# A change to a kernel

A Trainium2 kernel in raw Bass. Each change is traced through the code before it is run; then its result is given, and at the end why.

## The inputs

From the reference program:

~~~python
D_MODEL = 1024
BATCH = 1
SEQ = 512
DEPTH = 2
DEC_BATCH = 8
DEC_SEQ = 16
PAST_LEN = 512
CHUNK = 64
WINDOW = 128
N_WIN_CHUNKS = WINDOW // CHUNK
HEAD_DIM = 64
HEADS_A = 8
KV_HEADS_A = 2
GROUP = HEADS_A // KV_HEADS_A
SWA_SCALE = HEAD_DIM ** -0.5
HEADS_B = 8
Q_LORA = 384
KV_LORA = 128
NOPE_DIM = 64
ROPE_DIM = 32
V_DIM = 64
MLA_SCALE = (NOPE_DIM + ROPE_DIM) ** -0.5
ROPE_THETA = 10000.0
Q_BLOCK = 128
IN_SPLITS = (HEADS_A * HEAD_DIM, KV_HEADS_A * HEAD_DIM, KV_HEADS_A * HEAD_DIM, Q_LORA, KV_LORA, ROPE_DIM)
IN_W = sum(IN_SPLITS)
NUM_BUCKETS = 32
MAX_DIST = 128
D_FF = 2816
CONV_W = 3
ALPHA = (2 * DEPTH) ** 0.25
BETA = (8 * DEPTH) ** -0.25
LN_EPS = 1e-5
RMS_EPS = 1e-6
kernel_name = 'hybrid_swa_mla_convglu_stream_step'
f32 = jnp.float32
_drawn_inputs = setup_inputs
def setup_inputs(seed: int = 0) -> dict:
    key = jax.random.key(seed)
    ks = iter(jax.random.split(key, 32))
    def nrm(shape, scale):
        return jax.random.normal(next(ks), shape, f32) * scale
    L = DEPTH
    return {
        'x_prompt': nrm((BATCH, SEQ, D_MODEL), 1.0),
        'x_sample': nrm((DEC_BATCH, DEC_SEQ, D_MODEL), 1.0),
        'cache_swa_k': nrm((L, DEC_BATCH, WINDOW, KV_HEADS_A, HEAD_DIM), 1.0),
        'cache_swa_v': nrm((L, DEC_BATCH, WINDOW, KV_HEADS_A, HEAD_DIM), 1.0),
        'cache_mla_ckv': nrm((L, DEC_BATCH, PAST_LEN, KV_LORA), 1.0),
        'cache_mla_krope': nrm((L, DEC_BATCH, PAST_LEN, ROPE_DIM), 1.0),
        'state_conv': nrm((L, DEC_BATCH, CONV_W - 1, D_FF), 1.0),
        'rel_bias': nrm((NUM_BUCKETS, HEADS_A), 0.5),
        'w_in': nrm((L, D_MODEL, IN_W), D_MODEL ** -0.5),
        'attn_sinks': nrm((L, HEADS_A), 1.0),
        'q_norm': 1.0 + nrm((L, Q_LORA), 0.02),
        'w_uq': nrm((L, Q_LORA, HEADS_B, NOPE_DIM + ROPE_DIM), Q_LORA ** -0.5),
        'kv_norm': 1.0 + nrm((L, KV_LORA), 0.02),
        'w_uk': nrm((L, KV_LORA, HEADS_B, NOPE_DIM), KV_LORA ** -0.5),
        'w_uv': nrm((L, KV_LORA, HEADS_B, V_DIM), KV_LORA ** -0.5),
        'w_proj_a': nrm((L, HEADS_A * HEAD_DIM, D_MODEL), (HEADS_A * HEAD_DIM) ** -0.5),
        'w_proj_b': nrm((L, HEADS_B * V_DIM, D_MODEL), (HEADS_B * V_DIM) ** -0.5),
        'w_gate': nrm((L, D_MODEL, 2 * D_MODEL), D_MODEL ** -0.5),
        'b_gate': nrm((L, 2 * D_MODEL), 0.02),
        'w_out': nrm((L, D_MODEL, D_MODEL), D_MODEL ** -0.5 * BETA),
        'ln1_g': 1.0 + nrm((L, D_MODEL), 0.02),
        'ln1_b': nrm((L, D_MODEL), 0.02),
        'w_up': nrm((L, D_MODEL, 2 * D_FF), D_MODEL ** -0.5),
        'conv_w': nrm((L, CONV_W, D_FF), CONV_W ** -0.5),
        'conv_b': nrm((L, D_FF), 0.02),
        'w_down': nrm((L, D_FF, D_MODEL), D_FF ** -0.5 * BETA),
        'ln2_g': 1.0 + nrm((L, D_MODEL), 0.02),
        'ln2_b': nrm((L, D_MODEL), 0.02),
    }
def setup_inputs(seed=0):
    import zlib
    import numpy as np
    out = dict(_drawn_inputs(seed))
    spreads = {}
    factors = {'cache_mla_ckv': 2.826,
     'cache_mla_krope': 5.388,
     'rel_bias': 3.221,
     'attn_sinks': 8.0,
     'q_norm': 8.0,
     'kv_norm': 2.977,
     'b_gate': 8.0,
     'conv_b': 8.0}
    for name, (base, spread) in spreads.items():
        noise = np.random.default_rng([zlib.crc32(name.encode()), seed]).standard_normal(out[name].shape)
        drawn = base * np.exp(spread * noise) if base else spread * noise
        out[name] = __import__('jax').numpy.asarray(drawn.astype(out[name].dtype))
    for name, factor in factors.items():
        out[name] = (out[name] * factor).astype(out[name].dtype)
    return out
~~~

## The kernel

This version passes the check below. Parts that the changes do not touch are left out, as marked.

~~~python
from contextlib import ExitStack
import numpy as np
import concourse.bass as bass
from concourse import mybir
F32 = mybir.dt.float32
F32R = mybir.dt.float32r
ALU = mybir.AluOpType
ACT = mybir.ActivationFunctionType
AX = mybir.AxisListType.X
P = 128
DEPTH, D, SEQ, NREQ, TDEC, PAST, CHUNK, WINDOW = 2, 1024, 512, 8, 16, 512, 64, 128
TS = NREQ * TDEC
T = SEQ + TS
HT = T // 2
KD = D // P
# ... lines 16 to 21 left out
F1, F2 = 12, 10
BUCKETS = 32
ALPHA = (2 * DEPTH) ** 0.25
SWA_SCALE = HD ** -0.5
MLA_SCALE = (NOPE + ROPE) ** -0.5
LN_EPS, RMS_EPS = 1e-5, 1e-6
# ... lines 28 to 31 left out
BKEYS = PAST + TDEC
REL = 2 * P + WINDOW
# ... lines 34 to 40 stand in the diff
S_GP = S_UQ + 2
S_OUT = S_GP + 2 * KD
S_UP1 = S_OUT + 4
S_DN1 = S_UP1 + F1
S_UP2 = S_DN1 + KD
S_DN2 = S_UP2 + F2
assert NS == S_DN2 + KD and NS % 2 == 0
J_CQ, J_CKV, J_KR, J_QA0, J_SCQ, J_SCKV, J_QA2, J_KA, J_VA = 0, 3, 4, 5, 7, 8, 9, 11, 12
J_NOPE, J_ROPE, J_LAT, J_TOK = 13, 17, 21, 29
# ... lines 50 to 67 stand in the diff
V_QN = V_G1 + 4 * KD
V_KVN = V_QN + KQ
NV = V_KVN + 1
UNITS = [("Ap", i, g) for i in range(NB) for g in range(GROUPS)] + [("As", r, 0) for r in range(NREQ)]
# ... lines 72 to 76 left out
NU = len(UNITS)
BS_UNIT = [u for u, x in enumerate(UNITS) if x[0] == "Bs"]
AS_LAST = max(u for u, x in enumerate(UNITS) if x[0] == "As")
def build(nc, inp, out):
    ctx = ExitStack()
    with ctx:
        def sb(name, shape, dt=F32):
            return ctx.enter_context(nc.sbuf_tensor(name, shape, dt))
        x_hi = sb("x_hi", [P, KD, T], F32R)
        x_lo = sb("x_lo", [P, KD, T], F32R)
        w_raw = sb("w_raw", [P, 2, 2048])
        w_hi = sb("w_hi", [P, 2, 2048], F32R)
        w_lo = sb("w_lo", [P, 2, 2048], F32R)
        ident = sb("ident", [P, P])
        ones = sb("ones", [P, P])
        mask_q = sb("mask_q", [P, P])
        vec = sb("vec", [P, NV])
# ... lines 94 to 108 left out
        def place(name, at, shape, dt=F32):
            size = int(np.prod(shape[1:]))
            used[0] = max(used[0], at + size)
            with ExitStack() as s:
                if at:
                    s.enter_context(nc.sbuf_tensor("below_" + name, [P, at], F32))
                return s.enter_context(nc.sbuf_tensor(name, shape, dt))
# ... lines 116 to 164 left out
        h_hi = place("h_hi", 0, [P, KD, T], F32R)
        h_lo = place("h_lo", KD * T, [P, KD, T], F32R)
        ya_hi = place("ya_hi", 16 * T, [P, 4, T], F32R)
        ya_lo = place("ya_lo", 20 * T, [P, 4, T], F32R)
        yb_hi = place("yb_hi", 24 * T, [P, 4, T], F32R)
        yb_lo = place("yb_lo", 28 * T, [P, 4, T], F32R)
        gate_a = place("gate_a", 32 * T, [P, T])
        gate_b = place("gate_b", 33 * T, [P, T])
        mix_a = place("mix_a", 34 * T, [P, T])
# ... lines 174 to 181 stand in the diff
        f_ext = place("f_ext", 12 * T, [P, EXT + 2])
# ... lines 183 to 185 left out
        hf_lo = place("hf_lo", 24 * T, [P, F1, T], F32R)
# ... lines 187 to 192 left out
        def sem(name):
            return ctx.enter_context(nc.semaphore(name))
        raw_loaded = [sem("raw_loaded0"), sem("raw_loaded1")]
        raw_free, whi_ready, wlo_ready = sem("raw_free"), sem("whi_ready"), sem("wlo_ready")
        job_done, job_taken = sem("job_done"), sem("job_taken")
# ... lines 198 to 204 stand in the diff
            sem("sq_ready"), sem("rms_std"), sem("cq_scaled"), sem("cq_hi_ready"), sem("cq_lo_ready"))
        ckv_ready, kr_ready, qr_ready = sem("ckv_ready"), sem("kr_ready"), sem("qr_ready")
        bs_loaded = sem("bs_loaded")
        scores_done, peak_ready, exp_ready, probs_ready = (
            sem("scores_done"), sem("peak_ready"), sem("exp_ready"), sem("probs_ready"))
        turned, turned_act, turned_dve, out_done, out_taken = (
# ... lines 211 to 223 stand in the diff
        dve_chain = sem("dve_chain")
# ... lines 225 to 227 left out
        def halves(ap):
            return ap.rearrange("p (a n) -> p a n", a=2)
        def pair(n, parts=slice(0, P)):
            k = 2 * (n % 4)
            return ps[parts, k:k + 2, 0:HT]
        def flat(bank, n, parts=slice(0, P)):
            return ps[parts, bank:bank + 2, :].rearrange("p a n -> p (a n)")[:, 0:n]
        def settle(eng):
            eng.sem_inc(settled, 1)
# ... lines 237 to 253 left out
        def row(t, j):
            if isinstance(j, int):
                return t[:, j, :]
            return t[:, bass.ds(j, 1), :].rearrange("p a n -> p (a n)")
        def row4(t, j):
            if isinstance(j, int):
                return t[:, j]
            return t[:, bass.ds(j, 1)].rearrange("p a r n -> p (a r) n")
# ... lines 262 to 267 stand in the diff
            sp.dma_start(mask_q[:], inp["mask_q"]).then_inc(init_loaded, 16)
            sp.dma_start(rel_sb[:], inp["rel_bias"]).then_inc(init_loaded, 16)
            sp.dma_start(hot_sb[:], inp["hot"]).then_inc(init_loaded, 16)
# ... lines 271 to 278 left out
            with sp.Fori(0, DEPTH) as layer:
# ... lines 280 to 286 stand in the diff
                def load_loop(s0, n, per):
                    settle(sp)
                    with sp.Fori(0, n) as i:
# ... lines 290 to 297 stand in the diff
                sp.dma_start(cos_t[:], inp["cos"]).then_inc(par_loaded, 16)
                sp.dma_start(sin_t[:], inp["sin"]).then_inc(par_loaded, 16)
# ... lines 300 to 347 left out
                load_loop(S_OUT, 2, 2)
                load_loop(S_UP1, F1 // 2, 2)
# ... lines 350 to 355 stand in the diff
            sp.wait_ge(y_ready, KD)
            sp.dma_start(out["y_t"], res[:]).then_inc(stored, 16)
            sp.wait_ge(stored, 16 * (DEPTH * N_STORE + 1))
# ... lines 359 to 406 stand in the diff
                    A(cq_sq[:, k, :], src, ACT.Square).then_inc(sq_ready, 1)
# ... lines 408 to 445 left out
                def turned_half(u):
                    kind, i, g = UNITS[u]
                    b = u % 2
                    act.wait_ge(turned, layer * NU + u + 1)
                    if u >= 2:
# ... lines 451 to 460 stand in the diff
                        act.wait_ge(out_taken, layer * NU + NU)
                    A(ya_hi[:, k, :], y_a[:, k, :], ACT.Copy).then_inc(ya_hi_ready, 1)
                for k in range(4):
                    job(J_UV + k)
                    A(halves(yb_hi[:, k, :]), pair(J_UV + k), ACT.Copy).then_inc(yb_hi_ready, 1)
                def mix(j, ahead):
                    act.wait_ge(job_taken, layer * NJ + J_GP + 4 * j + 1)
# ... lines 468 to 501 stand in the diff
                    a = pair(job0)
                    A(f_ext[:, 2:2 + HT], a[:, 0, :], ACT.Copy)
# ... lines 504 to 517 left out
                def feed_half(f0, nf, s0, job0, after):
# ... lines 519 to 521 left out
                    for k in range(2):
                        feed(f0 + nf - 2 + k, k, nf - 2 + k, job0 + 2 * k, job0, lambda k: high(after + k))
                def down_half(s0, after):
# ... lines 525 to 539 stand in the diff
            def link(ins):
                chained[0] += 1
                ins.then_inc(dve_chain, 1)
                dve.wait_ge(dve_chain, chained[0])
# ... lines 544 to 546 left out
            TT, TSC, STT = dve.tensor_tensor, dve.tensor_scalar, dve.scalar_tensor_tensor
            dve.sem_inc(job_taken, 1)
            dve.sem_inc(layer_done, 1)
# ... lines 550 to 557 stand in the diff
                restart()
                def job(n):
                    dve.wait_ge(job_done, layer * NJ + JC + n + 1)
# ... lines 561 to 691 left out
                    dve.tensor_copy(to, src).then_inc(out_taken, 1)
# ... lines 693 to 708 stand in the diff
                for k in range(4):
                    dve.wait_ge(yb_hi_ready, layer * 4 + k + 1)
                    TT(halves(yb_lo[:, k, :]), pair(J_UV + k), halves(yb_hi[:, k, :].bitcast(F32)), ALU.subtract
# ... lines 712 to 721 stand in the diff
                    TT(mix_a[:], mix_a[:], mix_b[:], ALU.add).then_inc(mixed, 1)
# ... lines 723 to 725 left out
                def residual(n, k, j, n_loop):
                    dve.wait_ge(job_done, layer * NJ + JC + n_loop + j + 1)
                    r = row(res, j)
                    STT(halves(r), halves(row(x_hi, j).bitcast(F32)), ALPHA, pair(n + k), ALU.mult, ALU.add
# ... lines 730 to 759 stand in the diff
                    dve.wait_ge(ext_ready, layer * NF + j + 1)
                    dve.sem_inc(job_taken, 1)
# ... lines 762 to 785 left out
                settle(dve)
                with dve.Fori(0, 2) as i:
# ... lines 788 to 818 stand in the diff
                    if n >= 4:
                        pe.wait_ge(job_taken, layer * NJ + (n - 3 + 1) + i * per)
                    else:
                        pe.wait_ge(job_taken, layer * NJ + 1)
                def dense(n, s, tile0, tiles, hi, lo, k0=0, m=P, i=0, jper=0, sper=0, last=False, first=False):
                    start_job(n, False, i, jper)
                    if first:
                        pe.wait_ge(whi_ready, layer * NS + (s + 1) + i * sper)
                        pe.wait_ge(wlo_ready, layer * NS + (s + 1) + i * sper)
                    out_ = pair(n, slice(0, m))
                    for t in range(tiles):
                        k = k0 + t
                        c = (tile0 + t) * m
                        wh, wl = w_hi[:, s % 2, c:c + m], w_lo[:, s % 2, c:c + m]
                        for x, w in ((hi, wh), (lo, wh), (hi, wl)):
                            for a in range(2):
                                ins = MM(out_[:, a, :], w, x[:, k, a * HT:(a + 1) * HT],
                                         start=t == 0 and w is wh and x is hi, stop=t == tiles - 1 and w is wl)
                    ins.then_inc(job_done, 1)
                def full(n, lhs, rhs, first=True, last=True, out_=None):
                    out_ = pair(n) if out_ is None else out_
# ... lines 840 to 851 stand in the diff
                for n, tiles in ((J_SCQ, range(KQ)), (J_SCKV, [KQ])):
# ... lines 853 to 983 left out
                pe.wait_ge(job_taken, layer * NJ + J_UV + 1)
                pe.wait_ge(kr_ready, layer + 1)
# ... lines 986 to 998 stand in the diff
                    start_job(n, False)
                    for hh in range(2):
# ... lines 1001 to 1003 left out
                        MM(to[:, 0, :], lhs, q_lat[:, h, 0:HT], start=True, stop=True)
                        MM(to[:, 1, 0:SEQ - HT], lhs, q_lat[:, h, HT:SEQ], start=True, stop=True)
# ... lines 1006 to 1044 stand in the diff
                            dense(job0 + 2 * k + 1, s0 + k, KD, KD, x_hi, x_lo, last=True, **g)
                def down_half(s0, job0, nf):
                    settle(pe)
# ... lines 1048 to 1063 stand in the diff
def slabs_of(w_in, w_uq, w_gate, w_proj_a, w_proj_b, w_out, w_up, w_down):
    ar = np.arange
# ... lines 1066 to 1075 left out
    def slab(*parts):
        x = np.concatenate(parts, 1)
        out.append(np.concatenate([x, np.zeros((P, 2048 - x.shape[1]), x.dtype)], 1))
# ... lines 1079 to 1082 left out
    slab(*[tiles_of(rope[:, 4 * k:4 * k + 4][:, :, e].reshape(QL, P), ar(P))
           for k in range(2) for e in (ar(ROPE), swap)])
# ... lines 1085 to 1092 stand in the diff
        for j in range(f0, f1):
# ... lines 1094 to 1126 left out
def kernel(x_prompt, x_sample, cache_swa_k, cache_swa_v, cache_mla_ckv, cache_mla_krope, state_conv,
# ... lines 1128 to 1132 left out
    L = range(DEPTH)
# ... lines 1134 to 1140 left out
    arrays = constants() | {
# ... lines 1142 to 1148 stand in the diff
        "uv": n(w_uv).reshape(DEPTH, P, HEADS * VD),
# ... lines 1150 to 1159 left out
    inp = {k[3:]: nc.dram_tensor(k, v.shape, mybir.dt.from_np(v.dtype), kind="ExternalInput").ap()
           for k, v in arrays.items()}
    out = {k: nc.dram_tensor("out_" + k, v, F32, kind="ExternalOutput").ap() for k, v in OUTS.items()}
# ... lines 1163 to 1178 left out
~~~

## The check

Each version is built for the chip and then run in the instruction-level simulator with its race detector on. The run must end, and the outputs must be finite and agree with the reference within bounds. A version can fail by a data race, a semaphore race, a deadlock, NaN or inf, wrong values, a read of memory that it has not written, or a refusal by the build. The simulator fills memory that was never written with NaN and refuses most reads of bytes that still belong to an earlier tile.

## Change 1, to the kernel above

~~~diff
--- before.py
+++ after.py
@@ -34,7 +34,7 @@
 PITCH = HEADS * REL
 Z_W = [2048, 2048, 1024, 2048, 2048, 2048]
 UQ_W = [1536, 1536]
-GP_W = [2048, 1024]
+GP_W = [(KD + KD // 2) * P] * 2
 SLAB_W = (Z_W + UQ_W + GP_W * KD + [2048] * 4 + [2048] * F1 + [F1 * P] * KD + [2048] * F2 + [F2 * P] * KD)
 NS = len(SLAB_W)
 S_Z, S_UQ = 0, 6
@@ -50,18 +50,19 @@
 J_UV = 33
 J_GP = J_UV + 4
 J_OUT = J_GP + 4 * KD
-J_LN1 = J_OUT + KD
-J_UP1 = J_LN1 + 2
+J_UP1 = J_OUT + KD + 3
 J_DN1 = J_UP1 + 2 * F1
 J_UP2 = J_DN1 + KD
 J_DN2 = J_UP2 + 2 * F2
-J_LN2 = J_DN2 + KD
-NJ = J_LN2 + 2
+NJ = J_DN2 + KD + 3
 JC = 3
+def before_norm(job0, k):
+    return job0 + k + (k >= 2)
+J_SHIFT, J_SUM, J_SQUARES = 2, KD + 1, KD + 2
 LAST_JOB = ([1, 3, 4, 6, 10, 12, J_NOPE + 3, J_ROPE + 3] + [J_GP + 2 * k + 1 for k in range(2 * KD)]
-            + [J_OUT + 2 * k + 1 for k in range(4)] + [J_UP1 + 2 * k + 1 for k in range(F1)]
+            + [before_norm(J_OUT, 2 * k + 1) for k in range(4)] + [J_UP1 + 2 * k + 1 for k in range(F1)]
             + [J_DN1 + k for k in range(KD)] + [J_UP2 + 2 * k + 1 for k in range(F2)]
-            + [J_DN2 + k for k in range(KD)])
+            + [before_norm(J_DN2, k) for k in range(KD)])
 V_CW, V_CB, V_BG = 0, CW * NF, (CW + 1) * NF
 V_G1 = V_BG + 2 * KD
 V_B1, V_G2, V_B2 = V_G1 + KD, V_G1 + 2 * KD, V_G1 + 3 * KD
@@ -174,8 +175,11 @@
         mix_b = place("mix_b", 35 * T, [P, T])
         x_in = place("x_in", 16 * T, [P, KD, T])
         res = place("res", 16 * T, [P, KD, T])
-        sq = place("sq", 36 * T, [P, 2, T])
-        std = place("std", 38 * T, [P, T])
+        mean = place("mean", 34 * T, [P, T])
+        sum_d = place("sum_d", 35 * T, [P, T])
+        sum_sq = place("sum_sq", 36 * T, [P, T])
+        std = place("std", 36 * T, [P, T])
+        sq = place("sq", 37 * T, [P, 2, T])
         hf_hi = place("hf_hi", 0, [P, F1, T], F32R)
         EXT = 2 + SEQ + NREQ * (TDEC + 2)
         NC_ = EXT - 2
@@ -198,7 +202,6 @@
         init_loaded, init_done = sem("init_loaded"), sem("init_done")
         table_done, table_stored, bias_loaded = sem("table_done"), sem("table_stored"), sem("bias_loaded")
         bias_tab, bias_masked = sem("bias_tab"), sem("bias_masked")
-        x_hi_ready, x_lo_ready = sem("x_hi_ready"), sem("x_lo_ready")
         par_loaded = sem("par_loaded")
         sinks_ready = sem("sinks_ready")
         sq_ready, rms_std, cq_scaled, cq_hi_ready, cq_lo_ready = (
@@ -211,13 +214,16 @@
             sem("turned"), sem("turned_act"), sem("turned_dve"), sem("out_done"), sem("out_taken"))
         yb_hi_ready, ya_hi_ready, ya_lo_ready = sem("yb_hi_ready"), sem("ya_hi_ready"), sem("ya_lo_ready")
         gates_ready, mixed, h_hi_ready, h_lo_ready = sem("gates_ready"), sem("mixed"), sem("h_hi_ready"), sem("h_lo_ready")
-        res_ready, centred, ln_sq, ln_sq_used, ln_std, ln_scaled, xn_hi, xn_lo = (
-            sem("res_ready"), sem("centred"), sem("ln_sq"), sem("ln_sq_used"), sem("ln_std"), sem("ln_scaled"),
-            sem("xn_hi"), sem("xn_lo"))
+        res_ready, first_ready, shift_ready, shifted, sq_made = (
+            sem("res_ready"), sem("first_ready"), sem("shift_ready"), sem("shifted"), sem("sq_made"))
+        added_d, added_sq, mean_ready, mean_sq, ln_std, centred, ln_scaled, xn_hi, xn_lo = (
+            sem("added_d"), sem("added_sq"), sem("mean_ready"), sem("mean_sq"), sem("ln_std"), sem("centred"),
+            sem("ln_scaled"), sem("xn_hi"), sem("xn_lo"))
         ext_ready, conv_ready, gelu_ready, fh_ready, fh_hi_ready, fh_lo_ready = (
             sem("ext_ready"), sem("conv_ready"), sem("gelu_ready"), sem("fh_ready"), sem("fh_hi_ready"),
             sem("fh_lo_ready"))
         ext_clear = sem("ext_clear")
+        var_ready = sem("var_ready")
         stored, layer_done = sem("stored"), sem("layer_done")
         settled = sem("settled")
         y_ready = sem("y_ready")
@@ -262,6 +268,8 @@
         block = ctx.enter_context(nc.Block())
         @block.sync
         def _(sp):
+            for s in range(2):
+                sp.dma_start(w_raw[:, s, 0:SLAB_W[s]], inp["slabs"][s, :, 0:SLAB_W[s]]).then_inc(raw_loaded[s], 16)
             sp.dma_start(x_in[:], inp["x_t"]).then_inc(init_loaded, 16)
             sp.dma_start(ident[:], inp["ident"]).then_inc(init_loaded, 16)
             sp.dma_start(ones[:], inp["ones"]).then_inc(init_loaded, 16)
@@ -280,7 +288,7 @@
                 def load_slab(s, slab=None, first=None):
                     sp.wait_ge(raw_free, layer * NS + (s if slab is None else slab) + 1)
                     settle(sp)
-                    w = SLAB_W[s]
+                    w = SLAB_W[s % NS]
                     sp.dma_start(w_raw[:, s % 2, 0:w],
                                  inp["slabs"][bass.ds(layer * NS + (s if slab is None else slab), 1), :, 0:w]
                                  .rearrange("a p n -> p (a n)")).then_inc(raw_loaded[s % 2], 16)
@@ -290,8 +298,6 @@
                         for k in range(per):
                             load_slab(s0 + k, s0 + k + i * per)
                 at = lambda name: inp[name][bass.ds(layer, 1)]
-                load_slab(0)
-                load_slab(1)
                 sp.wait_ge(layer_done, layer + 1)
                 settle(sp)
                 sp.dma_start(vec[:], at("vec").rearrange("a p n -> p (a n)")).then_inc(par_loaded, 16)
@@ -350,6 +356,8 @@
                 load_loop(S_DN1, KD // 2, 2)
                 load_loop(S_UP2, F2 // 2, 2)
                 load_loop(S_DN2, KD // 2, 2)
+                load_slab(NS)
+                load_slab(NS + 1)
                 sp.wait_ge(ext_ready, layer * NF + NF)
                 settle(sp)
                 sp.dma_start(out["tail"][bass.ds(layer, 1)].rearrange("a p f n -> p (a f) n"), tail[:]).then_inc(stored, 16)
@@ -359,48 +367,75 @@
         @block.gpsimd
         def _(pool):
             pool.sem_inc(raw_free, 2)
+            def low(s, slab, layer=0):
+                w = SLAB_W[s % NS]
+                pool.wait_ge(whi_ready, layer * NS + slab + 1)
+                pool.tensor_tensor(w_lo[:, s % 2, 0:w], w_raw[:, s % 2, 0:w],
+                                   w_hi[:, s % 2, 0:w].bitcast(F32), ALU.subtract).then_inc(wlo_ready, 1)
+                pool.wait_ge(wlo_ready, layer * NS + slab + 1)
+                pool.sem_inc(raw_free, 1)
+            low(0, 0)
+            low(1, 1)
             with pool.Fori(0, DEPTH) as layer:
-                def low(s, slab):
-                    w = SLAB_W[s]
-                    pool.wait_ge(whi_ready, layer * NS + slab + 1)
-                    pool.tensor_tensor(w_lo[:, s % 2, 0:w], w_raw[:, s % 2, 0:w],
-                                       w_hi[:, s % 2, 0:w].bitcast(F32), ALU.subtract).then_inc(wlo_ready, 1)
-                    pool.wait_ge(wlo_ready, layer * NS + slab + 1)
-                    pool.sem_inc(raw_free, 1)
                 def low_loop(s0, n):
                     with pool.Fori(0, n) as i:
                         for k in range(2):
-                            low(s0 + k, s0 + k + i * 2)
-                for s in range(S_GP):
-                    low(s, s)
+                            low(s0 + k, s0 + k + i * 2, layer)
+                def add_up(which, k):
+                    base = (layer * 2 + which)
+                    pool.wait_ge(shifted, base * KD + k + 1)
+                    if k >= 2:
+                        pool.wait_ge(added_d, base * (KD - 2) + k - 1)
+                    pool.tensor_tensor(sum_d[:], res[:, 0, :] if k == 1 else sum_d[:], res[:, k, :], ALU.add
+                                       ).then_inc(added_d, 1)
+                    pool.wait_ge(sq_made, base * KD + k + 1)
+                    if k >= 2:
+                        pool.wait_ge(added_sq, base * (KD - 2) + k - 1)
+                    pool.tensor_tensor(sum_sq[:], sq[:, 0, :] if k == 1 else sum_sq[:], sq[:, k % 2, :], ALU.add
+                                       ).then_inc(added_sq, 1)
+                for s in range(2, S_GP):
+                    low(s, s, layer)
                 low_loop(S_GP, KD)
-                low_loop(S_OUT, 2)
-                low_loop(S_UP1, F1 // 2)
+                for k in range(3):
+                    low(S_OUT + k, S_OUT + k, layer)
+                add_up(0, 1)
+                add_up(0, 2)
+                low(S_OUT + 3, S_OUT + 3, layer)
+                add_up(0, 3)
+                add_up(0, 4)
+                low(S_UP1, S_UP1, layer)
+                add_up(0, 5)
+                add_up(0, 6)
+                low(S_UP1 + 1, S_UP1 + 1, layer)
+                low_loop(S_UP1 + 2, F1 // 2 - 1)
                 low_loop(S_DN1, KD // 2)
                 low_loop(S_UP2, F2 // 2)
-                low_loop(S_DN2, KD // 2)
+                for k in range(3):
+                    low(S_DN2 + k, S_DN2 + k, layer)
+                for k in range(1, KD - 1):
+                    low(S_DN2 + k + 2, S_DN2 + k + 2, layer)
+                    add_up(1, k)
+                low(NS + 1, NS + 1, layer)
         @block.scalar
         def _(act):
             A = act.activation
             act.wait_ge(init_loaded, 96)
             for k in range(KD):
-                A(x_hi[:, k, :], x_in[:, k, :], ACT.Copy).then_inc(x_hi_ready, 1)
+                A(x_hi[:, k, :], x_in[:, k, :], ACT.Copy).then_inc(xn_hi, 1)
+            for s in range(2):
+                act.wait_ge(raw_loaded[s], 16)
+                A(w_hi[:, s, 0:SLAB_W[s]], w_raw[:, s, 0:SLAB_W[s]], ACT.Copy).then_inc(whi_ready, 1)
             with act.Fori(0, DEPTH) as layer:
                 def high(s, i=0, per=0, jper=0):
-                    w = SLAB_W[s]
+                    w = SLAB_W[s % NS]
                     slab = s + i * per
                     act.wait_ge(raw_loaded[s % 2], layer * (NS * 8) + 8 * (slab - s % 2) + 16)
-                    if s < 2:
-                        act.wait_ge(job_done, layer * NJ + (JC - 2))
-                    else:
-                        act.wait_ge(job_done, layer * NJ + (JC + LAST_JOB[s - 2] + 1) + i * jper)
+                    act.wait_ge(job_done, layer * NJ + (JC + LAST_JOB[s - 2] + 1) + i * jper)
                     A(w_hi[:, s % 2, 0:w], w_raw[:, s % 2, 0:w], ACT.Copy).then_inc(whi_ready, 1)
                 def job(n):
                     act.wait_ge(job_done, layer * NJ + JC + n + 1)
                 def taken(n):
                     act.wait_ge(job_taken, layer * NJ + n + 2)
-                high(0)
-                high(1)
                 for k in range(KQ + 1):
                     taken(J_CQ + k)
                     src = cqz[:, k, :] if k < KQ else ckv_t[:]
@@ -451,10 +486,11 @@
                         act.wait_ge(out_done, layer * NU + u - 1)
                     A(*turned_copy(u, 0), ACT.Copy).then_inc(turned_act, 1)
                 exps(0)
+                exps(1)
                 for u in range(NU):
-                    if u + 1 < NU:
-                        exps(u + 1)
                     turned_half(u)
+                    if u + 2 < NU:
+                        exps(u + 2)
                 act.wait_ge(out_taken, layer * NU + AS_LAST + 1)
                 for k in range(4):
                     if k == 0:
@@ -468,34 +504,51 @@
                     act.wait_ge(job_done, layer * NJ + JC + J_GP + 4 * j + 1)
                     A(halves(gate_a[:]), pair(J_GP), ACT.Sigmoid, bias=vec[:, bass.ds(V_BG + j, 1)]
                       ).then_inc(gates_ready, 1)
-                    act.wait_ge(job_done, layer * NJ + JC + J_GP + 4 * j + 2)
-                    A(halves(gate_b[:]), pair(J_GP + 1), ACT.Sigmoid, bias=vec[:, bass.ds(V_BG + KD + j, 1)]
+                    ahead(0)
+                    act.wait_ge(job_done, layer * NJ + JC + J_GP + 4 * j + 3)
+                    A(halves(gate_b[:]), pair(J_GP + 2), ACT.Sigmoid, bias=vec[:, bass.ds(V_BG + KD + j, 1)]
                       ).then_inc(gates_ready, 1)
-                    ahead(0)
+                    ahead(1)
                     act.wait_ge(mixed, layer * KD + j + 1)
                     A(row(h_hi, j), mix_a[:], ACT.Copy).then_inc(h_hi_ready, 1)
-                    ahead(1)
                 with act.Fori(0, KD - 1) as j:
                     mix(j, lambda k: high(S_GP + 2 + k, j, 2, 4))
                 mix(KD - 1, lambda k: high(S_OUT + k))
-                def norm(which, job0, v_beta):
+                def shift(which, job0):
+                    act.wait_ge(job_done, layer * NJ + JC + job0 + J_SHIFT + 1)
+                    A(halves(mean[:]), pair(job0 + J_SHIFT), ACT.Copy, scale=-1.0 / P).then_inc(shift_ready, 1)
+                def square(which, k):
+                    base = layer * 2 + which
+                    act.wait_ge(shifted, base * KD + k + 1)
+                    if k >= 2:
+                        act.wait_ge(added_sq, base * (KD - 2) + max(k - 2, 1))
+                    A(sq[:, k % 2, :], res[:, k, :], ACT.Square).then_inc(sq_made, 1)
+                def norm(which, job0, v_beta, ahead):
+                    base = layer * 2 + which
+                    act.wait_ge(shifted, base * KD + KD)
+                    act.wait_ge(job_done, layer * NJ + JC + job0 + J_SUM + 1)
+                    A(halves(mean[:]), pair(job0 + J_SUM), ACT.Copy, scale=-1.0 / D).then_inc(mean_ready, 1)
+                    act.wait_ge(mean_ready, base + 1)
+                    act.wait_ge(added_sq, base * (KD - 2) + KD - 2)
+                    A(sq[:, 0, :], mean[:], ACT.Square).then_inc(mean_sq, 1)
+                    act.wait_ge(var_ready, base + 1)
+                    A(std[:], std[:], ACT.Sqrt, bias=LN_EPS).then_inc(ln_std, 1)
+                    ahead()
                     for k in range(KD):
-                        n = (layer * 2 + which) * KD + k
-                        act.wait_ge(centred, n + 1)
-                        act.wait_ge(ln_sq_used, n + 1)
-                        A(sq[:, k % 2, :], res[:, k, :], ACT.Square).then_inc(ln_sq, 1)
-                    act.wait_ge(job_done, layer * NJ + JC + job0 + 2)
-                    A(halves(std[:]), pair(job0 + 1), ACT.Sqrt, bias=LN_EPS, scale=1.0 / D).then_inc(ln_std, 1)
-                    for k in range(KD):
-                        n = (layer * 2 + which) * KD + k
-                        act.wait_ge(ln_scaled, n + 1)
+                        act.wait_ge(ln_scaled, base * KD + k + 1)
                         A(x_hi[:, k, :], res[:, k, :], ACT.Identity, bias=vec[:, v_beta + k:v_beta + k + 1]
                           ).then_inc(xn_hi, 1)
+                shift(0, J_OUT)
                 high(S_OUT + 2)
+                for k in range(3):
+                    square(0, k)
                 high(S_OUT + 3)
+                square(0, 3)
+                square(0, 4)
                 high(S_UP1)
-                high(S_UP1 + 1)
-                norm(0, J_LN1, V_B1)
+                for k in range(5, KD):
+                    square(0, k)
+                norm(0, J_OUT, V_B1, lambda: high(S_UP1 + 1))
                 def feed(j, k, jj, job0, n_first, ahead):
                     act.wait_ge(job_done, layer * NJ + JC + n_first + 2 * jj + 1)
                     act.wait_ge(conv_ready, layer * NF + j + 1)
@@ -525,15 +578,22 @@
                     with act.Fori(0, KD // 2 - 1) as i:
                         for k in range(2):
                             high(s0 + 2 + k, i, 2, 2)
-                    if after is not None:
-                        high(after)
-                        high(after + 1)
+                    high(after)
+                    high(after + 1)
                 act.wait_ge(ext_clear, layer + 1)
                 feed_half(0, F1, S_UP1, J_UP1, S_DN1)
                 down_half(S_DN1, S_UP2)
                 feed_half(F1, F2, S_UP2, J_UP2, S_DN2)
-                down_half(S_DN2, None)
-                norm(1, J_LN2, V_B2)
+                high(S_DN2 + 2)
+                shift(1, J_DN2)
+                high(S_DN2 + 3)
+                square(1, 0)
+                square(1, 1)
+                for k in range(2, KD - 1):
+                    high(S_DN2 + 2 + k)
+                    square(1, k)
+                square(1, KD - 1)
+                norm(1, J_DN2, V_B2, lambda: high(NS + 1))
         @block.vector
         def _(dve):
             chained = [0]
@@ -550,8 +610,8 @@
             dve.sem_inc(conv_ready, 1)
             dve.sem_inc(fh_ready, 1)
             for k in range(KD):
-                dve.wait_ge(x_hi_ready, k + 1)
-                TT(x_lo[:, k, :], x_in[:, k, :], x_hi[:, k, :].bitcast(F32), ALU.subtract).then_inc(x_lo_ready, 1)
+                dve.wait_ge(xn_hi, k + 1)
+                TT(x_lo[:, k, :], x_in[:, k, :], x_hi[:, k, :].bitcast(F32), ALU.subtract).then_inc(xn_lo, 1)
             dve.wait_ge(table_done, 1)
             dve.tensor_copy(tab_sb[:], ps[:, :, 0:REL]).then_inc(bias_tab, 1)
             with dve.Fori(0, DEPTH) as layer:
@@ -693,16 +753,15 @@
                 dve.wait_ge(sinks_ready, layer * 2 + 2)
                 dve.wait_ge(bias_masked, layer * 2 + 2)
                 peaks(0)
+                peaks(1)
                 normalise(0)
                 for u in range(NU):
-                    if u + 1 < NU:
-                        peaks(u + 1)
                     turned_half(u)
                     if u + 1 < NU:
                         normalise(u + 1)
-                    if u >= 1:
-                        take_out(u - 1)
-                take_out(NU - 1)
+                    if u + 2 < NU:
+                        peaks(u + 2)
+                    take_out(u)
                 for k in range(4):
                     dve.wait_ge(ya_hi_ready, layer * 4 + k + 1)
                     TT(ya_lo[:, k, :], y_a[:, k, :], ya_hi[:, k, :].bitcast(F32), ALU.subtract).then_inc(ya_lo_ready, 1)
@@ -712,10 +771,13 @@
                        ).then_inc(job_taken, 1)
                 settle(dve)
                 with dve.Fori(0, KD) as j:
+                    dve.wait_ge(gates_ready, (layer * KD + j) * 2 + 1)
+                    dve.sem_inc(job_taken, 1)
+                    dve.wait_ge(job_done, layer * NJ + JC + J_GP + 4 * j + 2)
+                    TT(halves(mix_a[:]), pair(J_GP + 1), halves(gate_a[:]), ALU.mult).then_inc(job_taken, 1)
+                    dve.wait_ge(job_taken, layer * NJ + J_GP + 4 * j + 3)
                     dve.wait_ge(gates_ready, (layer * KD + j) * 2 + 2)
-                    dve.sem_inc(job_taken, 2)
-                    dve.wait_ge(job_done, layer * NJ + JC + J_GP + 4 * j + 3)
-                    TT(halves(mix_a[:]), pair(J_GP + 2), halves(gate_a[:]), ALU.mult).then_inc(job_taken, 1)
+                    dve.sem_inc(job_taken, 1)
                     dve.wait_ge(job_done, layer * NJ + JC + J_GP + 4 * j + 4)
                     TT(halves(mix_b[:]), pair(J_GP + 3), halves(gate_b[:]), ALU.mult).then_inc(job_taken, 1)
                     dve.wait_ge(job_taken, layer * NJ + J_GP + 4 * j + 5)
@@ -730,30 +792,65 @@
                         ).then_inc(job_taken, 1)
                     dve.wait_ge(job_taken, layer * NJ + n_loop + j + 2)
                     STT(r, row(x_lo, j).bitcast(F32), ALPHA, r, ALU.mult, ALU.add).then_inc(res_ready, 1)
+                def take_shift(which, job0):
+                    base = layer * 2 + which
+                    dve.wait_ge(job_taken, layer * NJ + job0 + J_SHIFT + 1)
+                    dve.wait_ge(shift_ready, base + 1)
+                    dve.sem_inc(job_taken, 1)
+                    for k in range(2):
+                        TT(res[:, k, :], res[:, k, :], mean[:], ALU.add).then_inc(shifted, 1)
+                def last_sum(which, n, k):
+                    job(n)
+                    TT(halves(res[:, k, :]), pair(n), halves(res[:, k, :]), ALU.add).then_inc(shifted, 1)
+                    dve.wait_ge(shifted, (layer * 2 + which) * KD + k + 1)
+                    dve.sem_inc(job_taken, 1)
                 def norm(which, job0, v_gain, v_beta):
-                    job(job0)
+                    base = layer * 2 + which
+                    def centre(k):
+                        TT(res[:, k, :], res[:, k, :], mean[:], ALU.add).then_inc(centred, 1)
+                    def low(k):
+                        dve.wait_ge(xn_hi, base * KD + (KD + k + 1))
+                        STT(x_lo[:, k, :], res[:, k, :], vec[:, v_beta + k:v_beta + k + 1], x_hi[:, k, :].bitcast(F32),
+                            ALU.add, ALU.subtract).then_inc(xn_lo, 1)
+                    dve.wait_ge(mean_ready, base + 1)
+                    dve.sem_inc(job_taken, 1)
+                    dve.wait_ge(mean_sq, base + 1)
+                    job(job0 + J_SQUARES)
+                    STT(halves(std[:]), pair(job0 + J_SQUARES), 1.0 / D, halves(sq[:, 0, :]), ALU.mult, ALU.subtract
+                        ).then_inc(var_ready, 1)
+                    centre(0)
+                    centre(1)
+                    dve.wait_ge(ln_std, base + 1)
+                    dve.sem_inc(job_taken, 1)
+                    link(dve.reciprocal(std[:], std[:]))
                     for k in range(KD):
-                        STT(halves(res[:, k, :]), pair(job0), -1.0 / D, halves(res[:, k, :]), ALU.mult, ALU.add
-                            ).then_inc(centred, 1)
-                    dve.wait_ge(centred, (layer * 2 + which) * KD + KD)
-                    dve.sem_inc(job_taken, 1)
-                    dve.wait_ge(ln_std, layer * 2 + which + 1)
-                    link(dve.reciprocal(std[:], std[:]))
-                    dve.sem_inc(job_taken, 1)
-                    for k in range(KD):
+                        dve.wait_ge(centred, base * KD + k + 1)
                         STT(res[:, k, :], res[:, k, :], vec[:, v_gain + k:v_gain + k + 1], std[:], ALU.mult, ALU.mult
                             ).then_inc(ln_scaled, 1)
-                    for k in range(KD):
-                        n = (layer * 2 + which) * KD + k
-                        dve.wait_ge(xn_hi, n + 1)
-                        STT(x_lo[:, k, :], res[:, k, :], vec[:, v_beta + k:v_beta + k + 1], x_hi[:, k, :].bitcast(F32),
-                            ALU.add, ALU.subtract).then_inc(xn_lo, 1)
-                settle(dve)
-                with dve.Fori(0, 2) as i:
-                    for k in range(4):
-                        residual(J_OUT, k, i * 4 + k, J_OUT)
+                        if k + 2 < KD:
+                            centre(k + 2)
+                        if k >= 1:
+                            low(k - 1)
+                    low(KD - 1)
+                for k in range(KD):
+                    n = before_norm(J_OUT, k)
+                    if k < 2:
+                        job(n)
+                        STT(halves(res[:, k, :]), halves(x_hi[:, k, :].bitcast(F32)), ALPHA, pair(n), ALU.mult, ALU.add
+                            ).then_inc(job_taken, 1)
+                        dve.wait_ge(job_taken, layer * NJ + n + 2)
+                        ins = STT(res[:, k, :], x_lo[:, k, :].bitcast(F32), ALPHA, res[:, k, :], ALU.mult, ALU.add)
+                        if k == 0:
+                            ins.then_inc(first_ready, 1)
+                        else:
+                            link(ins)
+                            take_shift(0, J_OUT)
+                    else:
+                        link(STT(res[:, k, :], x_hi[:, k, :].bitcast(F32), ALPHA, mean[:], ALU.mult, ALU.add))
+                        link(STT(res[:, k, :], x_lo[:, k, :].bitcast(F32), ALPHA, res[:, k, :], ALU.mult, ALU.add))
+                        last_sum(0, n, k)
                 restart()
-                norm(0, J_LN1, V_G1, V_B1)
+                norm(0, J_OUT, V_G1, V_B1)
                 dve.memset(f_ext[:, 0:2], 0.0).then_inc(ext_clear, 1)
                 def feed(j, jj, job0, n_first):
                     w = lambda c: vec[:, bass.ds(V_CW + c * NF + j, 1)]
@@ -788,31 +885,40 @@
                     for k in range(4):
                         residual(J_DN1, k, i * 4 + k, J_DN1)
                 feed_half(F1, F2, J_UP2)
-                dve.wait_ge(res_ready, layer * (2 * KD) + 2 * KD)
-                settle(dve)
-                with dve.Fori(0, 2) as i:
-                    for k in range(4):
-                        j = i * 4 + k
-                        dve.wait_ge(job_done, layer * NJ + JC + J_DN2 + j + 1)
-                        TT(halves(row(res, j)), pair(J_DN2 + k), halves(row(res, j)), ALU.add).then_inc(job_taken, 1)
+                dve.wait_ge(res_ready, layer * KD + KD)
+                for k in range(KD):
+                    n = before_norm(J_DN2, k)
+                    r = res[:, k, :]
+                    if k < 2:
+                        job(n)
+                        ins = TT(halves(r), pair(n), halves(r), ALU.add)
+                        if k == 0:
+                            ins.then_inc(first_ready, 1)
+                            dve.wait_ge(first_ready, layer * 2 + 2)
+                        else:
+                            link(ins)
+                        dve.sem_inc(job_taken, 1)
+                        if k == 1:
+                            take_shift(1, J_DN2)
+                    else:
+                        link(TT(r, r, mean[:], ALU.add))
+                        last_sum(1, n, k)
                 restart()
-                norm(1, J_LN2, V_G2, V_B2)
-                dve.wait_ge(xn_lo, layer * (2 * KD) + 2 * KD)
+                norm(1, J_DN2, V_G2, V_B2)
+                dve.wait_ge(xn_lo, layer * (2 * KD) + 3 * KD)
                 dve.wait_ge(stored, layer * (16 * N_STORE) + 16 * N_STORE)
                 dve.sem_inc(layer_done, 1)
-            dve.wait_ge(xn_lo, DEPTH * 2 * KD)
+            dve.wait_ge(xn_lo, KD + DEPTH * 2 * KD)
             for k in range(KD):
                 TT(res[:, k, :], x_hi[:, k, :].bitcast(F32), x_lo[:, k, :].bitcast(F32), ALU.add).then_inc(y_ready, 1)
         @block.tensor
         def _(pe):
             MM = pe.matmul
             pe.sem_inc(job_done, JC)
-            pe.sem_inc(ln_sq_used, 2)
             pe.wait_ge(init_loaded, 96)
             for h in range(HEADS):
                 ins = MM(ps[:, h, 0:REL], rel_sb[:, h * P:(h + 1) * P], hot_sb[:], start=True, stop=True)
             ins.then_inc(table_done, 1)
-            pe.wait_ge(x_lo_ready, KD)
             pe.wait_ge(bias_tab, 1)
             with pe.Fori(0, DEPTH) as layer:
                 def start_job(n, first, i=0, per=0):
@@ -840,12 +946,28 @@
                     for a in range(2):
                         ins = MM(out_[:, a, :], lhs, rhs[:, a * HT:(a + 1) * HT], start=first, stop=last)
                     return ins
+                def four(n, s, before):
+                    for k in range(4):
+                        start_job(n + k, False)
+                    for t in range(KD):
+                        pe.wait_ge(xn_lo, before + t + 1)
+                        for j in range(4):
+                            slot = j // 2
+                            if t == 0 and j % 2 == 0:
+                                pe.wait_ge(whi_ready, layer * NS + s + slot + 1)
+                                pe.wait_ge(wlo_ready, layer * NS + s + slot + 1)
+                            out_ = pair(n + j)
+                            c = (j % 2 * KD + t) * P
+                            wh, wl = w_hi[:, slot, c:c + P], w_lo[:, slot, c:c + P]
+                            for x, w in ((x_hi, wh), (x_lo, wh), (x_hi, wl)):
+                                for a in range(2):
+                                    ins = MM(out_[:, a, :], w, x[:, t, a * HT:(a + 1) * HT],
+                                             start=t == 0 and w is wh and x is x_hi, stop=t == KD - 1 and w is wl)
+                            if t == KD - 1:
+                                ins.then_inc(job_done, 1)
                 def z(n, s, tile0, m=P, first=False, last=False):
                     dense(n, s, tile0, KD, x_hi, x_lo, m=m, first=first, last=last)
-                z(0, 0, 0, first=True)
-                z(1, 0, KD, last=True)
-                z(2, 1, 0, first=True)
-                z(3, 1, KD, last=True)
+                four(0, 0, layer * (2 * KD))
                 z(4, 2, 0, first=True, last=True)
                 z(5, 3, 0, first=True)
                 z(6, 3, KD, last=True)
@@ -986,13 +1108,12 @@
                 pe.wait_ge(qr_ready, layer * 2 + 2)
                 pe.wait_ge(par_loaded, layer * (16 * N_PAR) + 16 * N_PAR)
                 scores(0)
+                scores(1)
                 for u in range(NU):
-                    if u + 1 < NU:
-                        scores(u + 1)
                     turn(u)
-                    if u >= 1:
-                        values(u - 1)
-                values(NU - 1)
+                    if u + 2 < NU:
+                        scores(u + 2)
+                    values(u)
                 pe.wait_ge(out_taken, layer * NU + NU)
                 for k in range(4):
                     n = J_UV + k
@@ -1006,39 +1127,37 @@
                         ins = MM(to[:, 1, SEQ - HT:].rearrange("p (r n) -> p r n", r=NREQ), lhs,
                                  q_lat[:, :, SEQ + h * TDEC:SEQ + (h + 1) * TDEC], start=True, stop=True)
                     ins.then_inc(job_done, 1)
-                pe.wait_ge(ya_lo_ready, layer * 4 + 4)
-                pe.wait_ge(job_taken, layer * NJ + J_GP + 1)
                 settle(pe)
                 with pe.Fori(0, KD) as j:
                     g = dict(i=j, jper=4, sper=2)
                     dense(J_GP, S_GP, 0, KD, x_hi, x_lo, first=True, **g)
-                    dense(J_GP + 1, S_GP, KD, KD, x_hi, x_lo, last=True, **g)
-                    dense(J_GP + 2, S_GP + 1, 0, 4, ya_hi, ya_lo, first=True, **g)
-                    dense(J_GP + 3, S_GP + 1, 4, 4, yb_hi, yb_lo, last=True, **g)
+                    pe.wait_ge(ya_lo_ready, layer * 4 + 4)
+                    dense(J_GP + 1, S_GP, KD, 4, ya_hi, ya_lo, **g)
+                    dense(J_GP + 2, S_GP + 1, 0, KD, x_hi, x_lo, first=True, **g)
+                    pe.wait_ge(job_taken, layer * NJ + J_GP + 1)
+                    dense(J_GP + 3, S_GP + 1, KD, 4, yb_hi, yb_lo, **g)
                 pe.wait_ge(h_lo_ready, layer * KD + KD)
-                settle(pe)
-                with pe.Fori(0, 2) as i:
-                    for k in range(4):
-                        dense(J_OUT + k, S_OUT + k // 2, (k % 2) * KD, KD, h_hi, h_lo, first=k % 2 == 0,
-                              last=k % 2 == 1, i=i, jper=4, sper=2)
-                def norm(which, job0):
+                def sums(which, job0, k):
                     base = layer * 2 + which
-                    start_job(job0, False)
-                    pe.wait_ge(res_ready, layer * (2 * KD) + res_count[which])
-                    for k in range(KD):
-                        ins = full(job0, ones[:], res[:, k, :], k == 0, k == KD - 1)
-                    ins.then_inc(job_done, 1)
-                    start_job(job0 + 1, False)
-                    for k in range(KD):
-                        pe.wait_ge(ln_sq, base * KD + k + 1)
-                        full(job0 + 1, ones[:], sq[:, k % 2, :], k == 0, k == KD - 1).then_inc(ln_sq_used, 1)
-                    pe.wait_ge(ln_sq_used, base * KD + KD + 2)
-                    pe.sem_inc(job_done, 1)
-                res_count = {0: KD, 1: 2 * KD}
-                norm(0, J_LN1)
-                def up_half(s0, job0, nf):
+                    if k == 1:
+                        start_job(job0 + J_SHIFT, False)
+                        pe.wait_ge(first_ready, base + 1)
+                        full(job0 + J_SHIFT, ones[:], res[:, 0, :]).then_inc(job_done, 1)
+                    if k == KD - 1:
+                        for n, added, rest, made, last in (
+                                (job0 + J_SUM, added_d, sum_d[:], shifted, res[:, k, :]),
+                                (job0 + J_SQUARES, added_sq, sum_sq[:], sq_made, sq[:, k % 2, :])):
+                            start_job(n, False)
+                            pe.wait_ge(added, base * (KD - 2) + KD - 2)
+                            full(n, ones[:], rest, True, False)
+                            pe.wait_ge(made, base * KD + KD)
+                            full(n, ones[:], last, False, True).then_inc(job_done, 1)
+                for k in range(KD):
+                    dense(before_norm(J_OUT, k), S_OUT + k // 2, (k % 2) * KD, KD, h_hi, h_lo, first=k % 2 == 0)
+                    sums(0, J_OUT, k)
+                def up_half(s0, job0, n):
                     settle(pe)
-                    with pe.Fori(0, nf // 2) as i:
+                    with pe.Fori(0, n) as i:
                         for k in range(2):
                             g = dict(i=i, jper=4, sper=2)
                             dense(job0 + 2 * k, s0 + k, 0, KD, x_hi, x_lo, first=True, **g)
@@ -1048,16 +1167,15 @@
                     with pe.Fori(0, 2) as i:
                         for k in range(4):
                             dense(job0 + k, s0 + k, 0, nf, hf_hi, hf_lo, first=True, last=True, i=i, jper=4, sper=4)
-                pe.wait_ge(xn_lo, layer * (2 * KD) + KD)
-                up_half(S_UP1, J_UP1, F1)
+                four(J_UP1, S_UP1, layer * (2 * KD) + KD)
+                up_half(S_UP1 + 2, J_UP1 + 4, F1 // 2 - 1)
                 pe.wait_ge(fh_lo_ready, layer * NF + F1)
                 down_half(S_DN1, J_DN1, F1)
-                up_half(S_UP2, J_UP2, F2)
+                up_half(S_UP2, J_UP2, F2 // 2)
                 pe.wait_ge(fh_lo_ready, layer * NF + NF)
-                down_half(S_DN2, J_DN2, F2)
-                pe.wait_ge(job_taken, layer * NJ + J_LN2 + 1)
-                norm(1, J_LN2)
-                pe.wait_ge(xn_lo, layer * (2 * KD) + 2 * KD)
+                for k in range(KD):
+                    dense(before_norm(J_DN2, k), S_DN2 + k, 0, F2, hf_hi, hf_lo, first=True)
+                    sums(1, J_DN2, k)
 def tiles_of(w, cols):
     w = w[:, cols]
     return w.reshape(w.shape[0] // P, P, w.shape[1]).transpose(1, 0, 2).reshape(P, -1)
@@ -1085,8 +1203,8 @@
     pa = w_proj_a[np.concatenate(q_a)]
     for j in range(KD):
         c = j * P + ar(P)
-        slab(tiles_of(w_gate, c), tiles_of(w_gate, D + c))
-        slab(tiles_of(pa, c), tiles_of(w_proj_b, c))
+        slab(tiles_of(w_gate, c), tiles_of(pa, c))
+        slab(tiles_of(w_gate, D + c), tiles_of(w_proj_b, c))
     for j in range(0, KD, 2):
         slab(tiles_of(w_out, j * P + ar(P)), tiles_of(w_out, (j + 1) * P + ar(P)))
     for f0, f1 in ((0, F1), (F1, NF)):
@@ -1142,7 +1260,7 @@
         "x_t": x.T.reshape(KD, P, T).transpose(1, 0, 2),
         "rel_bias": np.repeat(n(rel_bias), P, 1),
         "slabs": np.concatenate([slabs_of(n(w_in)[l], n(w_uq)[l], n(w_gate)[l], n(w_proj_a)[l], n(w_proj_b)[l],
-                                          n(w_out)[l], n(w_up)[l], n(w_down)[l]) for l in L]),
+                                          n(w_out)[l], n(w_up)[l], n(w_down)[l]) for l in L] + [np.zeros((2, P, 2048), np.float32)]),
         "vec": np.stack([np.concatenate([rows_of(n(v)[l]) for v in (conv_w, conv_b, b_gate, ln1_g, ln1_b, ln2_g,
                                                                     ln2_b, q_norm, kv_norm)], 1) for l in L]),
         "ukp": ukp,
~~~

### Trace

1. Hunks in order.
- `GP_W` becomes two equal 1536 slabs. The job table gains a shift job inside each norm (`before_norm`, `J_SHIFT`, `J_SUM`, `J_SQUARES`).
- `mean`, `sum_d`, `sum_sq`/`std` and `sq` take 34T to 39T. Norm semaphores are renamed or added.
- SP preloads slabs 0 and 1, and each layer's tail loads `NS` and `NS+1`. The pool gets `add_up`.
- ACT gets `shift`, `square` and a new `norm`. Attention is reordered on DVE and PE.
- DVE changes the gate order, residuals and norms. PE gets `four`, `sums` and unrolled OUT and DN2.
- The host reorders the gate slabs and appends two zero slabs.

2. Job table: J_GP=37, J_OUT=69, J_UP1=80, J_DN1=104, J_UP2=112, J_DN2=132, NJ=143. OUT jobs are 69, 70, shift 71, 72..77, sum 78, squares 79. `LAST_JOB` has 8+16+4+12+8+10+8=66=NS entries. S_GP=8, S_OUT=24, S_UP1=28, and NS is even, so `slot = j // 2` in `four` agrees with s%2.

3. Does `four(J_UP1...)` take PSUM still in use? `start_job(83)` waits for job_taken 81, which is the initial 1 plus jobs 0..79. Job 79 is counted after `ln_std`, after DVE's read for `var_ready`. For n<4 the wait is `layer * NJ + 1`, so every prior job is taken. The four accumulators use distinct bank pairs; closed.

4. Counts on `job_taken`, norm 0: 70 gives 71+1=72, matching `take_shift`'s J_OUT+3=72. Shift gives 73, six `last_sum` calls give 79, sum gives 80, squares 81. Each bare `sem_inc` follows a wait on the preceding attached increment or on a chain that implies it. In the gate loop, the first bare increment follows `gates_ready`, which ACT raises only after job_taken J_GP+4j+1. Next, DVE's wait at J_GP+4j+3 equals 1+J_GP+4j+2. Closed.

5. Memory overlap: `hf_lo` spans 24T..36T with F1=12, and `mean` and `sum_d` lie in its tiles 10 and 11. Is `mean` overwritten onto live `hf_lo` in the second norm? `dense(before_norm(J_DN2, k), ..., 0, F2, hf_hi, hf_lo` reads 10 tiles, 24T..34T, so they are free. In norm 0 the old `mix_a`/`mix_b` readers precede `h_lo_ready` and job 69. The later DVE write of `hf_lo` follows job 78 and DVE's own centring. `sum_sq` shares bytes with `std`; DVE writes `std` after `job(job0 + J_SQUARES)`, by which time PE has read `sum_sq`. Closed. The top stays at 39T.

6. `sq` ring: square k waits `added_sq` at max(k-2,1). k=2 and 3 need add_up 1, k=4 needs add_up 2, k=7 needs add_up 5, exactly the last reader of the slot. The mean square goes to `sq[0]` after all six add_ups, while PE reads `sq[1]`. PE's `sum_d`, `sum_sq` waits use 6 per norm; `shifted` counts 2+6=8, `sq_made` 8 on both norms. Closed.

7. Same-engine reads: `first_ready` is not waited on by DVE in norm 0 before it adds `mean` to res[0]. PE waits on it, then ACT raises `shift_ready`, which DVE waits on; that closes it. `res[1]` is linked. The Trainium skill says the DRAIN after a DVE op does not make a read after write safe, and that a semaphore removes the stale read. For k>=2 two `link`s precede the PSUM add. `centred` precedes the scaling, and `xn_hi` precedes `low`.

8. Does centring overwrite `res` under a reader? ACT's squares are complete because job 79 needs `sq_made` 8; pool and PE reads end before job 78 and `added_d`. DVE waits for both `mean_ready` and job 79. Closed.

9. Deadlock, norm 0. ACT: shift, high(S_OUT+2), squares 0..2, high(S_OUT+3), squares 3 and 4, high(S_UP1), squares 5..7. Pool: low S_OUT..+2, add 1 and 2, low S_OUT+3, add 3 and 4, low S_UP1, add 5 and 6. Square 2 needs add 1, which needs squares 0 and 1. Add 2 needs job 72 (slab S_OUT+1) and square 2. high(S_OUT+3) needs job 73. Square 4 needs job 74, slab S_OUT+2, already lowered. high(S_UP1) needs job 75, same slab. Square 6 needs job 76 on slab S_OUT+3, lowered after add 2. Square 7 needs add 5, after low(S_UP1). high(S_UP1+1) needs job 77 and does not need xn. It drains.

10. Norm 1: ACT alternates high(S_DN2+2+k) and square(k). Middle trip k=4: high(S_DN2+6) needs job J_DN2+5 from slab S_DN2+4, which pool lowers before add 2, and add 2 needs square 2. Last k=6: high(NS) needs J_DN2+7 on slab S_DN2+6, lowered before add 4, needing square 4. Pool's k=6 lowers S_DN2+8=NS, then add 6; square 7 needs only add 5. It drains.

11. Slabs: after slabs 0 and 1, `raw_free` is 4 at most; slab 2 waits for 3. Slab NS in layer 1 reads index 132, one of the two added; 133 exists too. `raw_loaded` per slot grows 16 per two slabs, matching 8*(slab - s%2)+16. Slot reuse waits for the last job of slab s-2. Closed.

12. `xn_lo` starts at 8 and adds 16 per layer. Layer 1's `four` waits 16+t+1, the norm-1 counts 17..24. UP1 of layer 0 waits 9..16. DVE's layer-end wait is 24; the final wait is 40. Closed.

13. Gate slabs: 8 gate tiles then 4 projection tiles, 12*128=1536. PE uses tile0=KD with 4 tiles. `ya_lo_ready` precedes ya, and job_taken J_GP+1 precedes yb, counting every UV job. ACT's `pair(J_GP + 2)` and DVE's `pair(J_GP + 1)` match.

14. Attention: ACT's expanded order is unchanged: exps 0, exps 1, half 0, exps 2, half 1. PE keeps scores(u+2) between turn(u) and turn(u+1), and values(u) moves ahead of turn(u+1). DVE's peaks(u+2) still follows normalise(u+1); take_out(u) moves earlier. values(u) needs the halves of u, issued before. The inner waits and bank layout are left out. No printed line makes a cycle.

15. Mathematics: shift subtracts chunk 0's feature mean from all eight chunks; `mean` is minus the remaining mean, and variance is the mean square minus its square. PSUM enters each DVE instruction once, and the pool reads only SBUF. `res_ready` now counts 8 per layer, as its wait says. The bodies of `restart` and the feeds are left out; `link` in straight-line code keeps its own count.

16. The riskiest new access is writing `mean` and `sum_d` over `hf_lo` during DN2, closed by F2=10. The remaining risk is in unseen attention waits. The forecast is a pass.

Verdict before the run: it passes the check (chance of passing: 82 in 100).

### Result

The version passed the check.

## Why change 1 passed

A near version failed with a data race:

~~~text
RaceCondition: Single-core race (core 0)
WRITE(sq) without proper synchronization with prior op READ(sq) which is Pool instruction #46, but this WRITE is only synchronized with Pool instructions through #45.
Prior Instruction I-829 :  PL TensorTensor wait:S[added_sq]>=R[Pool_tmp_823] out=[dt.float32@sum_sq_set:[[640, 128], [1, 640]]] in=[dt.float32@sum_sq_set:[[640, 128], [1, 640]], dt.float32@sq_set:[[1280, 128], [1, 640]]] op=AluOpType.add  update:S[added_sq]++1
[cut]
~~~

From that version to this one:

~~~diff
--- before.py
+++ after.py
@@ -530,4 +530,5 @@
                     A(halves(mean[:]), pair(job0 + J_SUM), ACT.Copy, scale=-1.0 / D).then_inc(mean_ready, 1)
                     act.wait_ge(mean_ready, base + 1)
+                    act.wait_ge(added_sq, base * (KD - 2) + KD - 2)
                     A(sq[:, 0, :], mean[:], ACT.Square).then_inc(mean_sq, 1)
                     act.wait_ge(var_ready, base + 1)
~~~

The easiest place to break is the reuse of `sq` row 0 for the squared mean. ACT's `norm` writes `A(sq[:, 0, :], mean[:], ACT.Square)` while the pool's last `add_up`, k=6, also reads `sq[:, k % 2, :]`, and 6 % 2 = 0.

Without the added line, the write is held back only by waits that do not cover that read. `square` at k=7 waits for `added_sq` at max(7-2, 1) = 5 in this norm. The `J_SUM` job waits for `added_d` at 6, and `mean_ready` follows that job. But `add_up` issues the `sum_d` add first and the `sum_sq` add after it. The sixth `added_d` therefore says nothing about the sixth `sum_sq` add, which may still be reading row 0.

The near version's message fits this: a write of `sq` is ordered through Pool #45, and the read that is not covered is Pool #46, a `TensorTensor` with `sum_sq_set` as output. #45 is likely the sixth `sum_d` add and the ACT square likely the writer; the message prints neither.

`act.wait_ge(added_sq, base * (KD - 2) + KD - 2)` asks for all 6 adds and closes it. PE's last `sums` read uses `sq` row 1, so it does not meet this write. The rule, that an increment on one pool instruction does not cover the next one, is what the message enforces.

The trace in hindsight. The forecast was right. Step 6 decided it: it says the mean square goes to `sq[0]` "after all six add_ups", which is true, but it quotes no wait. The line is `act.wait_ge(added_sq, base * (KD - 2) + KD - 2)`. Step 16 ranked the `hf_lo` overlap as riskiest; the near version's race was on `sq`. Step 7's two `link`s before the PSUM add hold in the first norm only: in the second norm one `link`, on `TT(r, r, mean[:], ALU.add)`, precedes it, and it is enough.

Step 14 rested on left-out waits, and step 15 left the bodies of `restart` and the feeds open. The passing run settles those doubts for the simulated program; a run on a chip is not run.

To carry over. When a ring buffer's slot is reused for another value after the loop, check that the new writer waits for the slot's last reader. A semaphore raised by the instruction before that reader does not cover it.
